# MLP up-projection switched to activation-stationary products, with ReLU, a TensorE transpose and squaring on the way to the down-projection operand

A Trainium2 kernel in Tile, reviewed for correctness before it was run.

## The reference

~~~python
import jax, jax.numpy as jnp
from jax import lax
import numpy as np
D_MODEL = 2048
BATCH = 1
SEQ = 256
DEPTH = 1
MIX_WIDTH = D_MODEL
POOL_WIDTH = MIX_WIDTH // 2
POOL_WINDOWS = (2, 4, 8, 16)
POOL_GROUP = POOL_WIDTH // len(POOL_WINDOWS)
ATTN_WIDTH = MIX_WIDTH - POOL_WIDTH
HEAD_DIM = 128
N_HEADS = ATTN_WIDTH // HEAD_DIM
DILATED_PATTERNS = ((128, 1), (512, 4), (2048, 16))
MAX_WINDOW = max(w for w, _ in DILATED_PATTERNS)
Q_BLOCK = 128
IN_WIDTH = POOL_WIDTH + 3 * ATTN_WIDTH
D_FF = 4 * D_MODEL
NORM_EPS = 1e-6
kernel_name = "hybrid_pool_dilated_attn_block"
def rmsnorm(x, g):
    xf = x.astype(jnp.float32)
    y = xf * lax.rsqrt(jnp.mean(xf * xf, axis=-1, keepdims=True) + NORM_EPS)
    return (y * g.astype(jnp.float32)).astype(x.dtype)
def alibi_slopes():
    return 2.0 ** (-8.0 * jnp.arange(1, N_HEADS + 1, dtype=jnp.float32) / N_HEADS)
def pool_mixer(u, pool_w, pool_scale):
    B, S, _ = u.shape
    uf = u.astype(jnp.float32)
    cs = jnp.cumsum(uf, axis=1)
    pos = jnp.arange(1, S + 1, dtype=jnp.float32)[None, :, None]
    diffs = []
    for g, w in enumerate(POOL_WINDOWS):
        c = cs[..., g * POOL_GROUP:(g + 1) * POOL_GROUP]
        trailing = c - jnp.pad(c, ((0, 0), (w, 0), (0, 0)))[:, :S]
        mean = trailing / jnp.minimum(pos, float(w))
        diffs.append(mean - uf[..., g * POOL_GROUP:(g + 1) * POOL_GROUP])
    d = jnp.stack(diffs, axis=2).astype(u.dtype)
    y = jnp.einsum('bsgc,gcf->bsgf', d, pool_w).reshape(B, S, POOL_WIDTH)
    return y * pool_scale
def dilated_attention(q, k, v, slopes):
    B, S, H, Dh = q.shape
    scale = Dh ** -0.5
    kp = jnp.pad(k, ((0, 0), (MAX_WINDOW, 0), (0, 0), (0, 0)))
    vp = jnp.pad(v, ((0, 0), (MAX_WINDOW, 0), (0, 0), (0, 0)))
    qi = jnp.arange(Q_BLOCK)
    def block(b0):
        qb = lax.dynamic_slice_in_dim(q, b0, Q_BLOCK, axis=1).astype(jnp.float32) * scale
        kwin = lax.dynamic_slice_in_dim(kp, b0, Q_BLOCK + MAX_WINDOW, axis=1)
        vwin = lax.dynamic_slice_in_dim(vp, b0, Q_BLOCK + MAX_WINDOW, axis=1)
        ms, dens, nums = [], [], []
        for window, dil in DILATED_PATTERNS:
            dist = jnp.arange(window // dil + 1) * dil
            idx = qi[:, None] + MAX_WINDOW - dist[None, :]
            valid = (b0 + qi)[:, None] >= dist[None, :]
            kg = jnp.take(kwin, idx, axis=1).astype(jnp.float32)
            vg = jnp.take(vwin, idx, axis=1).astype(jnp.float32)
            s = jnp.einsum('bqhd,bqjhd->bqhj', qb, kg)
            s = s - slopes[:, None] * dist.astype(jnp.float32)[None, :]
            s = jnp.where(valid[None, :, None, :], s, -jnp.inf)
            m = jnp.max(s, axis=-1)
            p = jnp.exp(s - m[..., None])
            ms.append(m)
            dens.append(jnp.sum(p, axis=-1))
            nums.append(jnp.einsum('bqhj,bqjhd->bqhd', p, vg))
        m_all = jnp.stack(ms)
        w = jnp.exp(m_all - jnp.max(m_all, axis=0))
        den = jnp.sum(w * jnp.stack(dens), axis=0)
        num = jnp.sum(w[..., None] * jnp.stack(nums), axis=0)
        return num / den[..., None]
    starts = jnp.arange(S // Q_BLOCK) * Q_BLOCK
    out = lax.map(block, starts)
    return out.transpose(1, 0, 2, 3, 4).reshape(B, S, H * Dh).astype(q.dtype)
def setup_inputs(seed: int = 0) -> dict:
    key = jax.random.key(seed)
    ks = jax.random.split(key, 12)
    f32 = jnp.float32
    x = jax.random.normal(ks[0], (BATCH, SEQ, D_MODEL), f32)
    norm_mix_g = 1.0 + 0.05 * jax.random.normal(ks[1], (DEPTH, D_MODEL), f32)
    w_in = jax.random.normal(ks[2], (DEPTH, D_MODEL, IN_WIDTH), f32) * D_MODEL ** -0.5
    pool_w = jax.random.normal(ks[3], (DEPTH, len(POOL_WINDOWS), POOL_GROUP, POOL_GROUP), f32) * POOL_GROUP ** -0.5
    pool_scale = 1.0 + 0.1 * jax.random.normal(ks[4], (DEPTH, POOL_WIDTH), f32)
    pool_out_norm_g = 1.0 + 0.05 * jax.random.normal(ks[5], (DEPTH, POOL_WIDTH), f32)
    attn_out_norm_g = 1.0 + 0.05 * jax.random.normal(ks[6], (DEPTH, ATTN_WIDTH), f32)
    w_out = jax.random.normal(ks[7], (DEPTH, MIX_WIDTH, D_MODEL), f32) * MIX_WIDTH ** -0.5
    norm_mlp_g = 1.0 + 0.05 * jax.random.normal(ks[8], (DEPTH, D_MODEL), f32)
    w_up = jax.random.normal(ks[9], (DEPTH, D_MODEL, D_FF), f32) * D_MODEL ** -0.5
    w_down = jax.random.normal(ks[10], (DEPTH, D_FF, D_MODEL), f32) * D_FF ** -0.5
    norm_final_g = 1.0 + 0.05 * jax.random.normal(ks[11], (D_MODEL,), f32)
    return {"x": x, "norm_mix_g": norm_mix_g, "w_in": w_in, "pool_w": pool_w,
            "pool_scale": pool_scale, "pool_out_norm_g": pool_out_norm_g,
            "attn_out_norm_g": attn_out_norm_g, "w_out": w_out, "norm_mlp_g": norm_mlp_g,
            "w_up": w_up, "w_down": w_down, "norm_final_g": norm_final_g}
def reference(x, norm_mix_g, w_in, pool_w, pool_scale, pool_out_norm_g, attn_out_norm_g,
              w_out, norm_mlp_g, w_up, w_down, norm_final_g):
    B, S, _ = x.shape
    slopes = alibi_slopes()
    for l in range(DEPTH):
        h = rmsnorm(x, norm_mix_g[l])
        proj = h @ w_in[l]
        u = proj[..., :POOL_WIDTH]
        qkv = proj[..., POOL_WIDTH:].reshape(B, S, 3, N_HEADS, HEAD_DIM)
        y_pool = rmsnorm(pool_mixer(u, pool_w[l], pool_scale[l]), pool_out_norm_g[l])
        y_attn = rmsnorm(dilated_attention(qkv[:, :, 0], qkv[:, :, 1], qkv[:, :, 2], slopes),
                         attn_out_norm_g[l])
        x = x + jnp.concatenate([y_pool, y_attn], axis=-1) @ w_out[l]
        h = rmsnorm(x, norm_mlp_g[l])
        x = x + jnp.square(jax.nn.relu(h @ w_up[l])) @ w_down[l]
    return rmsnorm(x, norm_final_g)
_drawn_inputs = setup_inputs
def setup_inputs(seed=0):
    import zlib
    import numpy as np
    out = dict(_drawn_inputs(seed))
    spreads = {}
    factors = {}
    for name, (base, spread) in spreads.items():
        noise = np.random.default_rng([zlib.crc32(name.encode()), seed]).standard_normal(out[name].shape)
        drawn = base * np.exp(spread * noise) if base else spread * noise
        out[name] = __import__('jax').numpy.asarray(drawn.astype(out[name].dtype))
    for name, factor in factors.items():
        out[name] = (out[name] * factor).astype(out[name].dtype)
    return out
~~~

## The kernel before

This version passed the check below.

~~~python
from contextlib import ExitStack
import concourse.bass as bass
import concourse.tile as tile
from concourse import mybir
from concourse._compat import with_exitstack
F32 = mybir.dt.float32
F32R = mybir.dt.float32r
AF = mybir.ActivationFunctionType
OP = mybir.AluOpType
AX = mybir.AxisListType
P = 128
S = 256
TT = S // P
D = 2048
KT = D // P
POOL = 1024
HD = 128
GROUPS = 4
GW = POOL // GROUPS
DFF = 8192
CA = 512
CB = 256
EPS = 1e-6
SCALE = HD ** -0.5
AHEAD = 4
RAW_AHEAD = 3
WARM = 18
@with_exitstack
def hybrid_block(ctx: ExitStack, tc: tile.TileContext, xT, x, w_v, w_qkp, w_out, w_up, w_down,
                 pool_w, pool_scale, g_mix, g_cat, g_mlp, g_final, ident_in, negdist_in, lncount_in, out):
    nc = tc.nc
    ctx.enter_context(tc.manual_schedule())
    const = ctx.enter_context(tc.tile_pool(name="const", bufs=1))
    big = ctx.enter_context(tc.tile_pool(name="big", bufs=1))
    wraw = ctx.enter_context(tc.tile_pool(name="wraw", bufs=RAW_AHEAD + 1))
    wsplit = ctx.enter_context(tc.tile_pool(name="wsplit", bufs=AHEAD + 1))
    work = ctx.enter_context(tc.tile_pool(name="work", bufs=2))
    small = ctx.enter_context(tc.tile_pool(name="small", bufs=2))
    ps_acc = ctx.enter_context(tc.tile_pool(name="ps_acc", bufs=2, space=bass.MemoryType.PSUM))
    ps_tp = ctx.enter_context(tc.tile_pool(name="ps_tp", bufs=2, space=bass.MemoryType.PSUM))
    ps_at = ctx.enter_context(tc.tile_pool(name="ps_at", bufs=1, space=bass.MemoryType.PSUM))
    st = {}
    warm = const.tile([P, 1], F32, name="warm")
    nc.vector.memset(warm, 1.0)
    nc.scalar.activation(warm, warm, AF.Sqrt)
    zeros = const.tile([P, 256], mybir.dt.bfloat16, name="zeros")
    nc.vector.memset(zeros, 0.0)
    idle = ps_tp.tile([P, 256], F32, name="tp")
    for _ in range(WARM):
        nc.tensor.matmul(idle, zeros[:, :P], zeros, start=True, stop=True)
    gmix = const.tile([P, KT], F32, name="gmix")
    nc.gpsimd.dma_start(gmix, g_mix)
    h_op = big.tile([P, KT, 2, S], F32R, name="h_op", tag="setA")
    xt = big.tile([P, KT, S], F32, name="xt", tag="setB")
    def put(op, kt, src, gain):
        nc.scalar.activation(op[:, kt, 0], src, AF.Copy, scale=gain)
        nc.vector.scalar_tensor_tensor(op[:, kt, 1], src, gain, op[:, kt, 0].bitcast(F32),
                                       op0=OP.mult, op1=OP.subtract)
    def rsqrt_mean(ssq, n, name):
        width = ssq.shape[-1]
        m = small.tile([P, width], F32, name=name + "_m", tag="rs_m%d" % width)
        nc.vector.tensor_scalar(m, ssq, 1.0 / n, EPS, op0=OP.mult, op1=OP.add)
        s = small.tile([P, width], F32, name=name + "_s", tag="rs_s%d" % width)
        nc.scalar.activation(s, m, AF.Sqrt)
        r0 = small.tile([P, width], F32, name=name + "_r0", tag="rs_r0%d" % width)
        nc.vector.reciprocal(r0, s)
        t = small.tile([P, width], F32, name=name + "_t", tag="rs_t%d" % width)
        nc.vector.tensor_tensor(t, r0, r0, op=OP.mult)
        nc.vector.tensor_tensor(t, t, m, op=OP.mult)
        nc.vector.tensor_scalar(t, t, -0.5, 1.5, op0=OP.mult, op1=OP.add)
        r = const.tile([P, width], F32, name=name)
        nc.vector.tensor_tensor(r, r0, t, op=OP.mult)
        return r
    order = []
    raws, splits, accs, tasks = {}, {}, {}, {}
    def load(t, pieces=1, of=None):
        if t >= len(order):
            return
        if t not in raws:
            raws[t] = wraw.tile([P, 2048], F32, name="raw")
        n = 2048 // pieces
        for i in of or range(pieces):
            c = slice(i * n, (i + 1) * n)
            nc.sync.dma_start(raws[t][:, c], order[t]["w"][:, c])
    def split(s, pieces=1, of=None, by_vector=False):
        t, half = divmod(s, 2)
        if t >= len(order):
            return
        src = raws[t][:, half * 1024:(half + 1) * 1024]
        if s not in splits:
            splits[s] = (wsplit.tile([P, 1024], F32R, name="w_hi"), wsplit.tile([P, 1024], F32R, name="w_lo"))
        hi, lo = splits[s]
        n = 1024 // pieces
        for i in of or range(pieces):
            c = slice(i * n, (i + 1) * n)
            if by_vector:
                nc.vector.tensor_copy(hi[:, c], src[:, c])
            else:
                nc.scalar.activation(hi[:, c], src[:, c], AF.Copy)
            nc.vector.tensor_tensor(lo[:, c], src[:, c], hi[:, c].bitcast(F32), op=OP.subtract)
    whole, halves = (slice(0, CA),), (slice(0, CA // 2), slice(CA // 2, CA))
    def cuts_of(key, tt):
        return halves if tt == 1 and key == order[-1]["key"] else whole
    def sums(key, tt, cut):
        if cut in halves:
            n = halves.index(cut)
            if ("end", n) not in st:
                st["end", n] = ps_at.tile([P, CA], F32, name="end", tag=("sc", "pv")[n])
            return st["end", n][:, cut]
        return accs[key][:, tt, cut]
    def products(s, tts=range(TT), only=None, drop=True):
        t, half = divmod(s, 2)
        o = order[t]
        if half == 0 and o["first"]:
            accs[o["key"]] = ps_acc.tile([P, 2, 512], F32, name="acc")
        acc = accs[o["key"]]
        op = o["operand"]()
        hi, lo = splits[s]
        if drop:
            del splits[s]
        kts = o["kts"]
        kts = kts[half * len(kts) // 2:(half + 1) * len(kts) // 2]
        for i, kt in enumerate(kts):
            first = o["first"] and half == 0 and i == 0
            last = o["last"] and half == 1 and i == len(kts) - 1
            if o["form"] == "A":
                for tt in tts:
                    q = slice(tt * P, (tt + 1) * P)
                    a_hi, a_lo = op[:, kt, 0, q], op[:, kt, 1, q]
                    for cut in only or cuts_of(o["key"], tt):
                        p = sums(o["key"], tt, cut)
                        c = slice(i * CA + cut.start, i * CA + cut.stop)
                        nc.tensor.matmul(p, a_hi, hi[:, c], start=first, stop=False)
                        nc.tensor.matmul(p, a_hi, lo[:, c], start=False, stop=False)
                        nc.tensor.matmul(p, a_lo, hi[:, c], start=False, stop=last)
            else:
                for b in range(2):
                    c = slice(i * CB + b * P, i * CB + (b + 1) * P)
                    nc.tensor.matmul(acc[:, b], hi[:, c], op[:, kt].rearrange("p a s -> p (a s)"),
                                     start=first, stop=False)
                    nc.tensor.matmul(acc[:, b, S:], lo[:, c], op[:, kt, 0], start=False, stop=last)
    def add_a(w, key, kqs, operand, end):
        for n, kq in enumerate(kqs):
            order.append(dict(form="A", w=w(kq), kts=[kq * 4 + i for i in range(4)], key=key, first=n == 0,
                              last=n == len(kqs) - 1, operand=operand, end=end if n == len(kqs) - 1 else None))
    def add_b(w, key, operand, end):
        for n in range(2):
            order.append(dict(form="B", w=w(n), kts=[n * 8 + i for i in range(8)], key=key, first=n == 0,
                              last=n == 1, operand=operand, end=end if n == 1 else None))
    def at(step, f, *a):
        tasks.setdefault(step, []).append((f, a))
    def joined(key):
        acc = accs.pop(key)
        cross = work.tile([P, 2, S], F32, name="cross", tag="cross")
        nc.scalar.activation(cross, acc[:, :, S:], AF.Copy)
        z = work.tile([P, 2, S], F32, name="z", tag="z")
        nc.vector.tensor_tensor(z, acc[:, :, :S], cross, op=OP.add)
        return z
    def square_x(n):
        t = xt[:, n * 4:n * 4 + 4]
        nc.scalar.activation(t, t, AF.Square)
        nc.gpsimd.tensor_tensor(t[:, :2], t[:, :2], t[:, 2:], op=OP.add)
        if n == 0:
            st["sq", "x"] = const.tile([P, S], F32, name="sq_x")
            nc.gpsimd.tensor_tensor(st["sq", "x"], t[:, 0], t[:, 1], op=OP.add)
        else:
            for i in range(2):
                nc.gpsimd.tensor_tensor(st["sq", "x"], st["sq", "x"], t[:, i], op=OP.add)
    def norm_x():
        square_sums("x", D)
        st["rq"] = const.tile([P, TT], F32, name="rq")
        nc.vector.tensor_scalar(st["rq"], st["r", "x"], SCALE, None, op0=OP.mult)
    def spread_rx():
        p = ps_tp.tile([P, S], F32, name="tp")
        for tt in range(TT):
            nc.tensor.transpose(p[:, tt * P:(tt + 1) * P], st["r", "x"][:, tt:tt + 1].to_broadcast([P, P]), ident)
        st["rrow"] = const.tile([P, S], F32, name="rrow")
        nc.vector.tensor_copy(st["rrow"], p)
    def scaled(key):
        z = joined(key)
        nc.vector.tensor_tensor(z, z, st["rrow"][:, None, :].to_broadcast([P, 2, S]), op=OP.mult)
        return z
    def evac_qk(step, key):
        z = scaled(key) if key[0] == "k" else joined(key)
        t = work.tile([P, 2, 2, S], F32R, name=key[0] + "T", tag=key[0] + "T", bufs=2 if key[0] == "q" else 1)
        st[key] = t
        nc.scalar.activation(t[:, :, 0], z, AF.Copy)
        nc.vector.tensor_tensor(t[:, :, 1], z, t[:, :, 0].bitcast(F32), op=OP.subtract)
        if key[0] == "k":
            for i in range(2):
                h = key[1] * 2 + i
                b = step + 3 + 4 * i
                at(b, scores, h)
                at(b + 4, turn_p, h)
                at(b + 7, weigh, h)
            if key[1] == 3:
                at(step + 17, square_sums, "attn", POOL)
    def evac_v(step, key):
        acc = accs.pop(key)
        t = big.tile([P, TT, 2, CA], F32R, name="v_parts", tag="v%d" % key[1])
        st[key] = t
        for tt in range(TT):
            r = st["r", "x"][:, tt:tt + 1]
            nc.scalar.activation(t[:, tt, 0], acc[:, tt], AF.Copy, scale=r)
            nc.vector.scalar_tensor_tensor(t[:, tt, 1], acc[:, tt], r, t[:, tt, 0].bitcast(F32),
                                           op0=OP.mult, op1=OP.subtract)
    def scores(h):
        q, k = st["q", h // 2][:, h % 2], st["k", h // 2][:, h % 2]
        bias = work.tile([P, 384], F32, name="bias", tag="bias", bufs=1)
        nc.vector.scalar_tensor_tensor(bias, negdist, 2.0 ** -(h + 1), lncount, op0=OP.mult, op1=OP.add)
        p = ps_at.tile([P, 384], F32, name="sc", tag="sc")
        for qs, n, c in ((slice(P, 2 * P), S, slice(0, S)), (slice(0, P), P, slice(S, S + P))):
            nc.tensor.matmul(p[:, c], q[:, 0, qs], k[:, 0, :n], start=True, stop=False)
            nc.tensor.matmul(p[:, c], q[:, 0, qs], k[:, 1, :n], start=False, stop=False)
            nc.tensor.matmul(p[:, c], q[:, 1, qs], k[:, 0, :n], start=False, stop=True)
        s = work.tile([P, 384], F32, name="s", tag="s", bufs=1)
        for tt, c in ((1, slice(0, S)), (0, slice(S, S + P))):
            nc.vector.scalar_tensor_tensor(s[:, c], p[:, c], st["rq"][:, tt:tt + 1], bias[:, c],
                                           op0=OP.mult, op1=OP.add)
        m = small.tile([P, TT], F32, name="m", tag="m")
        nc.vector.tensor_reduce(m[:, 1:2], s[:, :S], axis=AX.X, op=OP.max, negate=True)
        nc.vector.tensor_reduce(m[:, 0:1], s[:, S:], axis=AX.X, op=OP.max, negate=True)
        den = small.tile([P, TT], F32, name="den", tag="den")
        e = work.tile([P, 384], F32, name="e", tag="e")
        nc.scalar.activation(e[:, :S], s[:, :S], AF.Exp, bias=m[:, 1:2], accum_out=den[:, 1:2])
        nc.scalar.activation(e[:, S:], s[:, S:], AF.Exp, bias=m[:, 0:1], accum_out=den[:, 0:1])
        rden = small.tile([P, TT], F32, name="rden", tag="rden")
        nc.vector.reciprocal(rden, den)
        nc.vector.tensor_scalar(e[:, :S], e[:, :S], rden[:, 1:2], None, op0=OP.mult)
        nc.vector.tensor_scalar(e[:, S:], e[:, S:], rden[:, 0:1], None, op0=OP.mult)
        st["e", h] = e
    def turn_p(h):
        e = st.pop(("e", h))
        p = ps_tp.tile([P, 384], F32, name="tp")
        for to, of in ((0, 2), (1, 0), (2, 1)):
            nc.tensor.transpose(p[:, to * P:(to + 1) * P], e[:, of * P:(of + 1) * P], ident)
        eT = work.tile([P, 2, 384], F32R, name="eT", tag="eT", bufs=1)
        nc.scalar.activation(eT[:, 0], p, AF.Copy)
        nc.vector.tensor_tensor(eT[:, 1], p, eT[:, 0].bitcast(F32), op=OP.subtract)
        st["eT", h] = eT
    def weigh(h):
        eT = st.pop(("eT", h))
        v = st["v", h // 4]
        c = slice(h % 4 * HD, (h % 4 + 1) * HD)
        p = ps_at.tile([P, S], F32, name="pv", tag="pv")
        for kt, o, e in ((0, slice(0, S), slice(0, S)), (1, slice(P, S), slice(S, S + P))):
            nc.tensor.matmul(p[:, o], v[:, kt, 0, c], eT[:, 0, e], start=kt == 0, stop=False)
            nc.tensor.matmul(p[:, o], v[:, kt, 0, c], eT[:, 1, e], start=False, stop=False)
            nc.tensor.matmul(p[:, o], v[:, kt, 1, c], eT[:, 0, e], start=False, stop=kt == 1)
        put(y_op(), 8 + h, p, gcat[:, 8 + h:9 + h])
        squares("attn", p, 1.0, h == 0)
    def y_op():
        if "y" not in st:
            st["y"] = big.tile([P, KT, 2, S], F32R, name="y_op", tag="setB")
        return st["y"]
    def squares(name, src, scale, first):
        if first:
            st["sq", name] = const.tile([P, S], F32, name="sq_" + name)
            nc.scalar.activation(st["sq", name], src, AF.Square, scale=scale)
        else:
            t = work.tile([P, S], F32, name="sqt", tag="sqt", bufs=1)
            nc.scalar.activation(t, src, AF.Square, scale=scale)
            nc.gpsimd.tensor_tensor(st["sq", name], st["sq", name], t, op=OP.add)
    def square_sums(name, n):
        p = ps_tp.tile([P, TT], F32, name="tp")
        for tt in range(TT):
            nc.tensor.matmul(p[:, tt:tt + 1], st["sq", name][:, tt * P:(tt + 1) * P], ones, start=True, stop=True)
        st["r", name] = rsqrt_mean(p, n, "r_" + name)
    def evac_pool(step, key):
        g = key[1]
        a = u = scaled(key)
        w = 1
        for n in range(g + 1):
            b = work.tile([P, 2, S], F32, name="win", tag="cross")
            nc.vector.tensor_tensor(b[:, :, w:], a[:, :, w:], a[:, :, :S - w], op=OP.add)
            nc.vector.tensor_copy(b[:, :, :w], a[:, :, :w])
            a, w = b, 2 * w
        nc.vector.tensor_tensor(a[:, :, :w], a[:, :, :w], rpos[:, None, :w].to_broadcast([P, 2, w]), op=OP.mult)
        nc.vector.tensor_scalar(a[:, :, w:], a[:, :, w:], 1.0 / w, None, op0=OP.mult)
        nc.vector.tensor_tensor(a, a, u, op=OP.subtract)
        d = work.tile([P, 2, 2, S], F32R, name="d", tag="qT")
        def part():
            nc.scalar.activation(d[:, :, 0], a, AF.Copy)
            nc.vector.tensor_tensor(d[:, :, 1], a, d[:, :, 0].bitcast(F32), op=OP.subtract)
        at(step + 1, part)
        def mix():
            p = ps_at.tile([P, 2, S], F32, name="sc", tag="sc")
            for b in range(2):
                for k in range(2):
                    c = slice((g * 2 + k) * GW + b * P, (g * 2 + k) * GW + (b + 1) * P)
                    w_hi, w_lo = (part[:, c] for part in st["pw"])
                    nc.tensor.matmul(p[:, b], w_hi, d[:, k, 0], start=k == 0, stop=False)
                    nc.tensor.matmul(p[:, b], w_hi, d[:, k, 1], start=False, stop=False)
                    nc.tensor.matmul(p[:, b], w_lo, d[:, k, 0], start=False, stop=k == 1)
            for b in range(2):
                n = g * 2 + b
                put(y_op(), n, p[:, b], gpool[:, n:n + 1])
                squares("pool", p[:, b], psc[:, n:n + 1], n == 0)
        at(step + 6, mix)
        if g == GROUPS - 1:
            at(step + 10, square_sums, "pool", POOL)
    def h_operand():
        return h_op
    for kind, n in (("v", 0), ("q", 0), ("k", 0), ("p", 0), ("q", 1), ("k", 1), ("p", 1), ("v", 1),
                    ("p", 2), ("q", 2), ("k", 2), ("p", 3), ("q", 3), ("k", 3)):
        if kind == "v":
            add_a(lambda kq, n=n: w_v[n, kq], ("v", n), range(4), h_operand, evac_v)
        else:
            base, f = {"p": (0, evac_pool), "q": (4, evac_qk), "k": (8, evac_qk)}[kind]
            add_b(lambda i, n=base + n: w_qkp[n, i], (kind, n), h_operand, f)
    def load_rows():
        st["xr"] = [big.tile([P, D], F32, name="xr", tag="late%d" % tt) for tt in range(TT)]
        for tt in range(TT):
            nc.sync.dma_start(st["xr"][tt], x[tt * P:(tt + 1) * P, :])
    def evac_out(step, key):
        name, c = key
        acc = accs.pop(key)
        xr = st["xr"]
        cols = slice(c * CA, (c + 1) * CA)
        for tt in range(TT):
            nc.vector.scalar_tensor_tensor(xr[tt][:, cols], acc[:, tt], st["r", name][:, tt:tt + 1], xr[tt][:, cols],
                                           op0=OP.mult, op1=OP.add)
        if name == "pool":
            return
        if c == 0:
            st["x1"] = big.tile([P, KT, 2, S], F32R, name="x1_op", tag="setA")
        x1 = st["x1"]
        def turn(i):
            p = ps_tp.tile([P, 2, S], F32, name="tp")
            for b in range(2):
                k = c * 4 + 2 * i + b
                for tt in range(TT):
                    nc.tensor.transpose(p[:, b, tt * P:(tt + 1) * P], xr[tt][:, k * P:(k + 1) * P], ident)
            for b in range(2):
                k = c * 4 + 2 * i + b
                put(x1, k, p[:, b], gmlp[:, k:k + 1])
        at(step + 1, turn, 0)
        at(step + 1, turn, 1)
        for tt in range(TT):
            at(step + 2, row_squares, "ss1", tt, c, cols)
        if c == 3:
            at(step + 6, norm_x1)
    def row_squares(name, tt, n, cols):
        if name not in st:
            st[name] = const.tile([P, TT, 5], F32, name=name)
        junk = work.tile([P, CA], F32, name="junk", tag="cross")
        nc.scalar.activation(junk[:, :cols.stop - cols.start], st["xr"][tt][:, cols], AF.Square,
                             accum_out=st[name][:, tt, n:n + 1])
    def row_norm(name, tts, n):
        ss = small.tile([P, len(tts)], F32, name=name + "_t", tag="ssf%d" % len(tts))
        nc.vector.tensor_reduce(ss, st[name][:, tts.start:tts.stop, :n], axis=AX.X, op=OP.add)
        return rsqrt_mean(ss, D, "%s_r%d" % (name, tts.start))
    def norm_x1():
        r = row_norm("ss1", range(TT), 4)
        st["r1sq"] = const.tile([P, TT], F32, name="r1sq")
        nc.vector.tensor_tensor(st["r1sq"], r, r, op=OP.mult)
    n_in = 2 * len(order)
    for name, kqs in (("pool", (0, 1)), ("attn", (2, 3))):
        for c in range(4):
            add_a(lambda kq, c=c: w_out[c, kq], (name, c), kqs, y_op, evac_out)
    def evac_up(step, key):
        b, c = key[1:]
        if c == 0:
            st["act", b] = big.tile([P, KT, 2, S], F32R, name="act", tag="setB")
        act = st["act", b]
        z = joined(key)
        nc.vector.scalar_tensor_tensor(z, z, 0.0, z, op0=OP.max, op1=OP.mult)
        k = slice(2 * c, 2 * c + 2)
        nc.scalar.activation(act[:, k, 0], z, AF.Copy)
        nc.vector.tensor_tensor(act[:, k, 1], z, act[:, k, 0].bitcast(F32), op=OP.subtract)
    def evac_down(step, key):
        b, c = key[1:]
        acc = accs.pop(key)
        xr = st["xr"]
        cols = slice(c * CA, (c + 1) * CA)
        for tt in range(TT):
            nc.vector.scalar_tensor_tensor(xr[tt][:, cols], acc[:, tt], st["r1sq"][:, tt:tt + 1], xr[tt][:, cols],
                                           op0=OP.mult, op1=OP.add)
        if b == 3:
            for tt in range(TT):
                row_squares("ss2", tt, c, cols)
                nc.vector.tensor_tensor(xr[tt][:, cols], xr[tt][:, cols], st["gfin"][:, cols], op=OP.mult)
    for b in range(4):
        for c in range(8):
            add_b(lambda i, b=b, c=c: w_up[b * 8 + c, i], ("u", b, c), lambda: st["x1"], evac_up)
        for c in range(4):
            add_a(lambda kq, b=b, c=c: w_down[b, c, kq], ("d", b, c), range(4), lambda b=b: st["act", b], evac_down)
    def load_xT(k0, n):
        nc.sync.dma_start(xt[:, k0:k0 + n], xT[:, k0:k0 + n, :])
    def put_xT(k0, n):
        for k in range(k0, k0 + n):
            put(h_op, k, xt[:, k], gmix[:, k:k + 1])
    load_xT(0, 1)
    load(0, pieces=4, of=(0,))
    load_xT(1, 1)
    load(0, pieces=4, of=(1,))
    load_xT(2, 2)
    load(0, pieces=4, of=(2, 3))
    for t in (1, 2, 3):
        for half in range(2):
            load_xT(4 * t + 2 * half, 2)
            load(t, pieces=4, of=(2 * half, 2 * half + 1))
    split(0, pieces=2, of=(0,), by_vector=True)
    put_xT(0, 1)
    put_xT(1, 1)
    split(0, pieces=2, of=(1,))
    put_xT(2, 2)
    split(1, pieces=2)
    put_xT(4, 2)
    split(2, pieces=2)
    put_xT(6, 2)
    split(3, pieces=2)
    put_xT(8, 2)
    for i in range(3):
        at(i, put_xT, 10 + 2 * i, 2)
    for n in range(4):
        at(2 + n, square_x, n)
    at(9, norm_x)
    at(11, spread_rx)
    ident = const.tile([P, P], F32, name="ident")
    nc.gpsimd.dma_start(ident, ident_in)
    gcat = const.tile([P, KT], F32, name="gcat")
    nc.gpsimd.dma_start(gcat, g_cat)
    gmlp = const.tile([P, KT], F32, name="gmlp")
    nc.gpsimd.dma_start(gmlp, g_mlp)
    psc = const.tile([P, 8], F32, name="psc")
    nc.gpsimd.dma_start(psc, pool_scale)
    negdist = const.tile([P, 384], F32, name="negdist")
    lncount = const.tile([P, 384], F32, name="lncount")
    ones = const.tile([P, 1], F32, name="ones")
    nc.gpsimd.memset(ones, 1.0)
    rpos = const.tile([P, 16], F32, name="rpos")
    for n in range(16):
        nc.gpsimd.memset(rpos[:, n:n + 1], 1.0 / (n + 1))
    gpool = const.tile([P, 8], F32, name="gpool")
    nc.gpsimd.tensor_tensor(gpool, gcat[:, :8], psc, op=OP.mult)
    def load_bias():
        nc.sync.dma_start(negdist, negdist_in)
        nc.sync.dma_start(lncount, lncount_in)
    def load_pool_w():
        st["pw_raw"] = wraw.tile([P, 2048], F32, name="raw")
        nc.sync.dma_start(st["pw_raw"], pool_w)
    def split_pool_w(half):
        if half == 0:
            st["pw"] = (big.tile([P, 2048], F32R, name="pw_hi", tag="late0"),
                        big.tile([P, 2048], F32R, name="pw_lo", tag="late1"))
        c = slice(half * 1024, (half + 1) * 1024)
        hi, lo = (part[:, c] for part in st["pw"])
        nc.scalar.activation(hi, st["pw_raw"][:, c], AF.Copy)
        nc.vector.tensor_tensor(lo, st["pw_raw"][:, c], hi.bitcast(F32), op=OP.subtract)
    def load_final():
        st["gfin"] = big.tile([P, D], F32, name="gfin", tag="v0")
        nc.sync.dma_start(st["gfin"], g_final.to_broadcast([P, D]))
    def halve_final():
        nc.scalar.activation(st["gfin"], st["gfin"], AF.Copy, scale=-0.5)
    at(10, load_bias)
    at(11, load_pool_w)
    at(14, split_pool_w, 0)
    at(16, split_pool_w, 1)
    at(n_in, load_rows)
    at(n_in + 60, load_final)
    at(n_in + 68, halve_final)
    def finish(tt, cuts):
        xr = st["xr"][tt]
        ss = st["ss2"][:, tt]
        base = D - CA
        for n, cut in enumerate(cuts):
            cols = slice(base + cut.start, base + cut.stop)
            nc.vector.scalar_tensor_tensor(xr[:, cols], sums(order[-1]["key"], tt, cut), st["r1sq"][:, tt:tt + 1],
                                           xr[:, cols], op0=OP.mult, op1=OP.add)
            row_squares("ss2", tt, 3 + n, cols)
            if n == len(cuts) - 2:
                nc.vector.tensor_tensor(ss[:, 2:3], ss[:, 2:3], ss[:, 3:4], op=OP.add)
        last = ss[:, 2 + len(cuts):3 + len(cuts)]
        m = small.tile([P, 1], F32, name="m_end", tag="m_end")
        nc.vector.tensor_scalar(m, last, ss[:, 2:3], 1.0 / D, op0=OP.add, op1=OP.mult)
        s = small.tile([P, 1], F32, name="s_end", tag="s_end")
        nc.scalar.activation(s, m, AF.Sqrt)
        r0 = small.tile([P, 1], F32, name="r0_end", tag="r0_end")
        nc.vector.reciprocal(r0, s)
        t = small.tile([P, 1], F32, name="t_end", tag="t_end")
        nc.vector.scalar_tensor_tensor(t, r0, r0, m, op0=OP.mult, op1=OP.mult)
        r = small.tile([P, 1], F32, name="r_end", tag="r_end")
        nc.vector.scalar_tensor_tensor(r, t, -3.0, r0, op0=OP.add, op1=OP.mult)
        for n, (c0, c1) in enumerate(((0, 256), (256, 768), (768, 1280), (1280, 1536), (1536, 2048))):
            cols = slice(c0, c1)
            if c0 >= base:
                nc.vector.scalar_tensor_tensor(xr[:, cols], xr[:, cols], r, st["gfin"][:, cols],
                                               op0=OP.mult, op1=OP.mult)
            elif n % 2:
                nc.scalar.activation(xr[:, cols], xr[:, cols], AF.Copy, scale=r)
            else:
                nc.vector.tensor_scalar(xr[:, cols], xr[:, cols], r, None, op0=OP.mult)
            nc.sync.dma_start(out[tt * P:(tt + 1) * P, cols], xr[:, cols])
    def sum_early():
        ss = st["ss2"]
        nc.vector.tensor_tensor(ss[:, :, 2:3], ss[:, :, 2:3], ss[:, :, 1:2], op=OP.add)
        nc.vector.scalar_tensor_tensor(ss[:, :, 2:3], ss[:, :, 0:1], D * EPS, ss[:, :, 2:3], op0=OP.add, op1=OP.add)
    n_steps = 2 * len(order)
    at(n_steps - 6, sum_early)
    tail = 4
    for s in range(n_steps - tail):
        split(s + AHEAD, pieces=2 if s < 4 else 1)
        if s % 2 == 0:
            load(s // 2 + RAW_AHEAD + 1)
        products(s)
        t, half = divmod(s, 2)
        if half == 1 and order[t]["end"]:
            if t == 3:
                at(s + 3, order[t]["end"], s, order[t]["key"])
            else:
                order[t]["end"](s, order[t]["key"])
        for f, a in tasks.pop(s, ()):
            f(*a)
    assert not tasks
    for s in range(n_steps - tail, n_steps):
        products(s, tts=(0,), drop=False)
    finish(0, whole)
    for cut in halves:
        for s in range(n_steps - tail, n_steps):
            products(s, tts=(1,), only=(cut,), drop=False)
    finish(1, halves)
def kernel(x, norm_mix_g, w_in, pool_w, pool_scale, pool_out_norm_g, attn_out_norm_g, w_out, norm_mlp_g,
           w_up, w_down, norm_final_g):
    import numpy as np
    import concourse.bacc as bacc
    from concourse.bass_utils import run_bass_kernel_spmd
    def tiles(w, k, c):
        rows, cols = w.shape
        return np.ascontiguousarray(
            w.reshape(rows // D, KT // k, k, P, cols // c, c).transpose(0, 4, 1, 3, 2, 5)
        ).reshape(rows // D, cols // c, KT // k, P, k * c)
    def columns(g):
        return np.ascontiguousarray(g.reshape(-1, P).T)
    i = np.arange(P)[:, None]
    dist = np.concatenate([P + i - np.arange(S)[None], i - np.arange(P)[None]], axis=1)
    count = (dist <= 128) * 1 + (dist % 4 == 0) + (dist % 16 == 0)
    count = np.where(dist >= 0, count, 0)
    lncount = np.where(count > 0, np.log(np.maximum(count, 1)), -1e30).astype(np.float32)
    x2 = np.asarray(x).reshape(S, D)
    w_in2 = np.asarray(w_in)[0]
    arrays = {
        "xT": np.ascontiguousarray(x2.T.reshape(KT, P, S).transpose(1, 0, 2)),
        "x": np.ascontiguousarray(x2),
        "w_v": tiles(w_in2[:, 3072:], 4, CA)[0],
        "w_qkp": tiles(w_in2[:, :3072], 8, CB)[0],
        "w_out": tiles(np.asarray(w_out)[0], 4, CA)[0],
        "w_up": tiles(np.asarray(w_up)[0], 8, CB)[0],
        "w_down": tiles(np.asarray(w_down)[0], 4, CA),
        "pool_w": np.ascontiguousarray(
            np.asarray(pool_w)[0].reshape(GROUPS, 2, P, GW).transpose(2, 0, 1, 3)).reshape(P, GROUPS * 2 * GW),
        "pool_scale": columns(np.asarray(pool_scale)[0]),
        "g_mix": columns(np.asarray(norm_mix_g)[0]),
        "g_cat": columns(np.concatenate([np.asarray(pool_out_norm_g)[0], np.asarray(attn_out_norm_g)[0]])),
        "g_mlp": columns(np.asarray(norm_mlp_g)[0]),
        "g_final": np.ascontiguousarray(np.asarray(norm_final_g).reshape(1, D)),
        "ident_in": np.eye(P, dtype=np.float32),
        "negdist_in": (-dist).astype(np.float32),
        "lncount_in": lncount,
    }
    nc = bacc.Bacc("TRN2", target_bir_lowering=False, num_devices=1)
    args = {n: nc.dram_tensor(n + "_dram", a.shape, mybir.dt.from_np(a.dtype), kind="ExternalInput").ap()
            for n, a in arrays.items()}
    out = nc.dram_tensor("out_dram", (S, D), F32, kind="ExternalOutput").ap()
    with tile.TileContext(nc) as tc:
        hybrid_block(tc, out=out, **args)
    r = run_bass_kernel_spmd(nc, [{n + "_dram": a for n, a in arrays.items()}], core_ids=[0])
    return r.results[0]["out_dram"].reshape(1, S, D)
~~~

## The change

The up-projection used the weights as the stationary operand and needed the `joined` add of two PSUM halves to get its transposed result. This version gives it the same activation-stationary form as the V, output and down projections, with 512-column weight tiles and three accumulating products per tile. The result is then token-major, so ScalarE applies ReLU into a staging tile `y`. TensorE transposes that tile in two batches on the following steps, and the squared values are split into the high and low parts of `act`.

~~~diff
--- before.py
+++ after.py
@@ -362,13 +362,25 @@
         b, c = key[1:]
         if c == 0:
             st["act", b] = big.tile([P, KT, 2, S], F32R, name="act", tag="setB")
         act = st["act", b]
-        z = joined(key)
-        nc.vector.scalar_tensor_tensor(z, z, 0.0, z, op0=OP.max, op1=OP.mult)
-        k = slice(2 * c, 2 * c + 2)
-        nc.scalar.activation(act[:, k, 0], z, AF.Copy)
-        nc.vector.tensor_tensor(act[:, k, 1], z, act[:, k, 0].bitcast(F32), op=OP.subtract)
+        acc = accs.pop(key)
+        y = work.tile([P, TT, CA], F32, name="y", tag="y")
+        for tt in range(TT):
+            nc.scalar.activation(y[:, tt], acc[:, tt], AF.Relu)
+        def turn(i):
+            p = ps_tp.tile([P, 2, S], F32, name="tp")
+            for j in range(2):
+                for tt in range(TT):
+                    cols = slice((2 * i + j) * P, (2 * i + j + 1) * P)
+                    nc.tensor.transpose(p[:, j, tt * P:(tt + 1) * P], y[:, tt, cols], ident)
+            z = work.tile([P, 2, S], F32, name="z", tag="z")
+            nc.scalar.activation(z, p, AF.Square)
+            k = slice(4 * c + 2 * i, 4 * c + 2 * i + 2)
+            nc.scalar.activation(act[:, k, 0], z, AF.Copy)
+            nc.vector.tensor_tensor(act[:, k, 1], z, act[:, k, 0].bitcast(F32), op=OP.subtract)
+        at(step + 1, turn, 0)
+        at(step + 2, turn, 1)
     def evac_down(step, key):
         b, c = key[1:]
         acc = accs.pop(key)
         xr = st["xr"]
@@ -380,10 +392,10 @@
             for tt in range(TT):
                 row_squares("ss2", tt, c, cols)
                 nc.vector.tensor_tensor(xr[tt][:, cols], xr[tt][:, cols], st["gfin"][:, cols], op=OP.mult)
     for b in range(4):
-        for c in range(8):
-            add_b(lambda i, b=b, c=c: w_up[b * 8 + c, i], ("u", b, c), lambda: st["x1"], evac_up)
+        for c in range(4):
+            add_a(lambda kq, b=b, c=c: w_up[b * 4 + c, kq], ("u", b, c), range(4), lambda: st["x1"], evac_up)
         for c in range(4):
             add_a(lambda kq, b=b, c=c: w_down[b, c, kq], ("d", b, c), range(4), lambda b=b: st["act", b], evac_down)
     def load_xT(k0, n):
         nc.sync.dma_start(xt[:, k0:k0 + n], xT[:, k0:k0 + n, :])
@@ -544,9 +556,9 @@
         "x": np.ascontiguousarray(x2),
         "w_v": tiles(w_in2[:, 3072:], 4, CA)[0],
         "w_qkp": tiles(w_in2[:, :3072], 8, CB)[0],
         "w_out": tiles(np.asarray(w_out)[0], 4, CA)[0],
-        "w_up": tiles(np.asarray(w_up)[0], 8, CB)[0],
+        "w_up": tiles(np.asarray(w_up)[0], 4, CA)[0],
         "w_down": tiles(np.asarray(w_down)[0], 4, CA),
         "pool_w": np.ascontiguousarray(
             np.asarray(pool_w)[0].reshape(GROUPS, 2, P, GW).transpose(2, 0, 1, 3)).reshape(P, GROUPS * 2 * GW),
         "pool_scale": columns(np.asarray(pool_scale)[0]),
~~~

## The check

The check is the build for the chip, then a run in the instruction-level simulator with its race detector on. The run must end, and the outputs must be finite and agree with the reference within bounds. The ways it can end:

A. it passes
B. a data race: two accesses to the same memory (SBUF, PSUM or DRAM) that nothing orders, a PSUM bank conflict among them
C. a semaphore race: a wait that different increments can meet, or an increment or clear that is not ordered with a wait and can change what the wait sees
D. deadlock or hang: instructions wait on each other for ever, whether the build finds the cycle, the simulator stops, or the run times out
E. NaN or inf turns up in an output or on the way
F. wrong values: finite, but they differ from the reference by more than the check allows
G. a read of memory that was never written or still holds another tile's data, or an access out of bounds
H. the build refuses the kernel: no space, an operand or instruction that the hardware rules do not allow, or a check of the builder such as low-precision accumulation
I. the chip stops the program with an error

## The review, before the run

**Weight layout and step count (safe).** `tiles(w_up, 4, CA)[0]` has shape [16, 4, 128, 2048], and `w_up[b * 4 + c, kq]` covers 4·4 column blocks of 512, which is 8192. Each `b` had 8 keys of 2 loads and now has 4 keys of 4 loads. That is 16 either way, so `n_steps`, `n_in + 60` and the tail do not move.

**Accumulation (safe).** The up keys take the `whole` cut, so each `tt` owns one full bank of `acc[:, tt, cut]`. The start flag falls on the first product of that bank, and no second group is open there.

**PSUM space (safe).** `ps_acc` takes 2×2 banks, `ps_tp` 2, and `sc` and `pv` 1 each, for 8 in total. The new transpose tile `[P, 2, S]` is 2 KiB and reuses tag `tp`.

**Indices (safe).** Column block `2 * i + j` of chunk `c` goes to `act` index `4 * c + 2 * i + j`, matching the row order of `w_down[b, c, kq]`. The square of ReLU equals the old `max(z,0)*z`. The row scale is still applied through `r1sq`.

**Order of writes and reads (safe).** For `c == 3`, `turn` runs at s+1 and s+2 and writes k 12..15. The down products first read k=12 at s+7. The first `x1` reads of k=12..15 come at step e+7 or later, while `evac_out` writes them at e+1. `act` takes `setB` only after the previous down block's last read in program order. `y` is rewritten 8 steps later with two slots, so no slot cycle appears.

**Engines and dtypes (safe).** ReLU and Square read fp32 PSUM on ScalarE. The transposes use fp32 `y` with the fp32 `ident`, as `evac_out` already does. VectorE's subtract has no PSUM input.

**SBUF space (least trust).** `y = work.tile([P, TT, CA], F32, name="y", tag="y")` is a new tag in a pool with `bufs=2`. It needs 2·512·4 = 4096 bytes per slot, so 8192 bytes per partition. All pools stay open for the whole kernel, so their sizes add.

Bytes per partition, small tiles rounded to 32:
- `big`: setA 32 KiB, setB 32 KiB, v0, v1, late0 and late1 8 KiB each: 98304.
- `wraw`: 4 × 8192 = 32768.
- `wsplit`: 5 × (4096 + 4096) = 40960.
- `work` before: cross 4096, z 4096, qT 8192, kT 4096, bias 1536, s 1536, e 3072, eT 3072, sqt 1024: 30720.
- `const`: 8192 for zeros, ident, negdist, lncount, rrow and three square sums, plus about 704 of small tiles: 8896.
- `small`: 13 tags × 2 × 32 = 832.

The total before is 212480 bytes, or 207.5 KiB. The Trainium skill's SBUF page gives trn2 224 KiB active per partition, of which about 208 KiB is usable after the 16 KiB DMA-descriptor scratch. The passing version therefore had about half a KiB free, which agrees with its many `bufs=1` and shared tags.

With `y` the total is 220672 bytes, or 215.5 KiB, about 7.5 KiB over. The edit frees nothing:
- `z` is still used in `turn`.
- `cross` is still used by the pool windows and by `junk`.
- `qT` and `kT` are dead by the MLP phase, but their slots stay reserved, and `y` does not share their tag.

One slot for `y` would still give 211.5 KiB. Giving `y` the tag `qT`, which has the same 4 KiB size and two slots, would have cost nothing.

The remaining doubt is whether the allocator's limit lies above 215.5 KiB. If it did, nothing else found here would fail.

Chances: A 11%, B 1%, C 0%, D 2%, E 0%, F 1%, G 1%, H 84%, I 0%.

Forecast: H.

## The result

The version was refused by the build.

~~~text
ValueError: Not enough space for pool "work" with 38 kb per partition, max_allocated=0 in MemoryType.SB. There was 31.15625 kb per partition left
  Pool allocated at kernel.py:37
  line 578, in kernel: hybrid_block(tc, out=out, **args)
~~~

## The repair

A later version passed the same check. Against the failing version:

~~~diff
--- before.py
+++ after.py
@@ -364,7 +364,7 @@
             st["act", b] = big.tile([P, KT, 2, S], F32R, name="act", tag="setB")
         act = st["act", b]
         acc = accs.pop(key)
-        y = work.tile([P, TT, CA], F32, name="y", tag="y")
+        y = work.tile([P, TT, CA], F32, name="y", tag="qT")
         for tt in range(TT):
             nc.scalar.activation(y[:, tt], acc[:, tt], AF.Relu)
         def turn(i):
~~~

## Why

**The fault.** The new line `y = work.tile([P, TT, CA], F32, name="y", tag="y")` opens a tag that no other tile in the pool uses. The pool is `work = ctx.enter_context(tc.tile_pool(name="work", bufs=2))`, so a new tag gets two slots of its own. One `y` takes 2 · 512 · 4 = 4096 bytes per partition, and two slots take 8 KiB.

**The requested size.** Before the change the tags of `work` added up as follows, in bytes per partition:

| tag | slots × size | total |
|---|---|---|
| cross | 2 × 2048 | 4096 |
| z | 2 × 2048 | 4096 |
| qT | 2 × 4096 | 8192 |
| kT | 1 × 4096 | 4096 |
| bias | 1 × 1536 | 1536 |
| s | 1 × 1536 | 1536 |
| e | 2 × 1536 | 3072 |
| eT | 1 × 3072 | 3072 |
| sqt | 1 × 1024 | 1024 |

The sum is 30720 bytes, which is 30 KiB. With `y` it is 38912 bytes, the "38 kb per partition" of the message.

**The space left.** The tool reports 31.15625 kb left when it places `work`. The code opens `const`, `big`, `wraw` and `wsplit` before it. Counted from their tiles these come to 8896 + 98304 + 32768 + 40960 = 180928 bytes, or 176.6875 KiB. Adding the reported remainder gives a limit of 207.84375 KiB. That agrees with the Trainium skill's page "SBUF — State Buffer", which puts the usable part of a trn2 partition near 208 KiB once the DMA-descriptor scratch is taken out.

So `work` is 6.84375 KiB too large. The `small` pool, opened after it, needs 832 bytes more. Before the change, 30 KiB for `work` and 0.8125 KiB for `small` fitted into 31.15625 KiB with about a third of a KiB to spare.

**Why the change freed nothing.** It removed the call `z = joined(key)` from `evac_up`. The tags `cross` and `z` remain in use, by `joined` in the first phase, by the pool windows, by `junk`, and by `z` in the new `turn`. The tags `qT` and `kT` have no reader left in the MLP phase, but their slots stay reserved while the pool is open.

**The repair.** Its only changed line gives `y` the tag `qT`. Tiles of one tag share the slots, sized to the largest of them. The query tile `[P, 2, 2, S]` and the pool tile `d` are both 4096 bytes, the same as `y`, and the tag already has two slots. The pool therefore returns to 30 KiB.

**Cure or silence.** It is a cure, because the users of the tag live in different phases.
- The input products are 32 loads, so they fill steps 0 to 63, and the last key, `("k", 3)`, ends at step 63.
- The last `scores` call, for head 7, is set for step 63 + 3 + 4 = 70. The last `mix` comes at step 61.
- The output projection fills steps 64 to 95, and the first up key ends at step 103, where `y` is first written.

The shared slots therefore hold no live query or `d` tile by then, and the repaired version passed with the race detector on.

**Unrelated lines.** The new `w_up` layout, the `add_a` call, the ReLU, the transposes and the squaring stand unchanged in the repaired version, so none of them fails this check.

**Not settled.** The tool prints no breakdown by tag. The split above is counted from the code, though its sum meets the printed 38 exactly. A single slot for `y` would make `work` 34 KiB, still above 31.15625; this was not run.

## On a chip

The build stops before there is a program, so no chip ever runs this version. The limit is not only a checker's rule: the Trainium skill's "SBUF — State Buffer" page says trn2 has 224 KiB per partition and about 208 KiB usable beside the DMA-descriptor ring, so the counted 215.5 KiB could only be placed by taking bytes from that ring. What that would do was not run.

## The review in hindsight

The review named the cause and the letter. The deciding step was the sum over all open pools, with the new term taken from this observation: "`y = work.tile([P, TT, CA], F32, name="y", tag="y")` is a new tag in a pool with `bufs=2`."

Its 30720 bytes for `work`, plus 8192 for `y`, give the tool's 38 kb exactly. Its figures for the four earlier pools, added to the reported 31.15625 kb, give 207.84375 KiB, close to the 208 KiB it assumed. Its "about 7.5 KiB over" counts `small` as well; the message stops at `work`, which alone is 6.84375 KiB over.

It also checked whether the edit freed a tag and found that `z` and `cross` stay in use. The remedy it suggested, the tag `qT`, is the one the repair uses. It did not count out the steps that separate the last reader of `qT` from the first write of `y`.

## What to carry to other kernels

When a change adds a tile with a new tag, multiply its bytes per partition by its slot count, which is the pool's `bufs` unless the tile gives its own, and add the result to every pool that is open at the same time. Compare the sum with about 208 KiB per partition on trn2, not with the full 224 KiB. A tag whose tiles are dead still holds its slots while its pool is open. A new tile no larger than the old ones adds no space if it takes that tag. Before sharing, check that the tag has enough slots for the tiles that are live together: those for the new tile's own lifetimes if its first write comes after the last reader of the old tiles, and those of the old tiles too if it does not.
